# A change to a kernel

A Trainium2 kernel in raw Bass. Each change is traced through the code before it is run; then its result is given, and at the end why.

## The inputs

From the reference program:

~~~python
D_MODEL = 1024
BATCH = 1
SEQ = 512
DEPTH = 2
DEC_BATCH = 8
DEC_SEQ = 1
PAST_LEN = 4096
PAGE_SIZE = 128
N_MIXERS = 2
N_MLA_LAYERS = (DEPTH + 1) // 2
N_DIL_LAYERS = DEPTH // 2
MLA_HEADS = 16
MLA_NOPE = 64
MLA_ROPE = 32
MLA_VDIM = 64
MLA_Q_LORA = 384
MLA_KV_LORA = 256
ROPE_THETA = 10000.0
MLA_BLOCK_Q = 128
DIL_GROUPS = ((128, 1), (512, 4), (2048, 16))
DIL_HEADS = 8
DIL_HEAD_DIM = 64
D_FF = 4 * D_MODEL
EPS = 1e-6
NEG_INF = -1e30
kernel_name = "mla_dilated_swa_hybrid_step"
~~~

The reference program's inputs, by name, type and shape:

~~~text
x_prompt: float32 [1, 512, 1024]
x_sample: float32 [8, 1, 1024]
cache_mla_ckv: float32 [1, 320, 128, 256]
cache_mla_kpe: float32 [1, 320, 128, 32]
page_table: int32 [8, 32]
state_dil_kv_w128: float32 [1, 8, 128, 2, 8, 64]
state_dil_kv_w512: float32 [1, 8, 512, 2, 8, 64]
state_dil_kv_w2048: float32 [1, 8, 2048, 2, 8, 64]
mla_w_dq: float32 [1, 1024, 384]
mla_g_q: float32 [1, 384]
mla_w_uq: float32 [1, 384, 1536]
mla_w_dkv: float32 [1, 1024, 288]
mla_g_kv: float32 [1, 256]
mla_w_uk: float32 [1, 256, 16, 64]
mla_w_uv: float32 [1, 256, 16, 64]
mla_w_o: float32 [1, 1024, 1024]
dil_w_qkv: float32 [1, 1024, 4608]
dil_w_o: float32 [1, 512, 1024]
norm_mix: float32 [2, 1024]
norm_ffn: float32 [2, 1024]
ffn_w_up: float32 [2, 1024, 4096]
ffn_w_down: float32 [2, 4096, 1024]
norm_final: float32 [1024]
~~~

## The kernel

This version passes the check below. Parts that the changes do not touch are left out, as marked.

~~~python
from contextlib import ExitStack
import numpy as np
import concourse.bass as bass
from concourse import mybir
F32 = mybir.dt.float32
F32R = mybir.dt.float32r
I32 = mybir.dt.int32
ALU = mybir.AluOpType
ACT = mybir.ActivationFunctionType
AX = mybir.AxisListType.X
P = 128
NS = 8
NP = 512
T = NS + NP
# ... lines 15 to 19 left out
H, NOPE, ROPE, VD = 16, 64, 32, 64
# ... lines 21 to 26 left out
KC = 8
MC = 256
WC = KC * MC
NB_T = NP // P
# ... lines 31 to 38 left out
class View:
    def __init__(self):
        self.n, self.per, self.i = {}, {}, None
    def at(self, name, back=0):
        base = self.n.get(name, 0) - back
        if self.i is not None and self.per.get(name):
# ... lines 45 to 59 left out
def program(nc, io):
    with ExitStack() as ctx:
        def sb(name, shape, dt=F32, at=None):
            return (at or ctx).enter_context(nc.sbuf_tensor(name, shape, dt))
# ... lines 64 to 66 left out
        wraw = sb("wraw", [P, 2, WC])
        cx = ExitStack()
        wt = sb("wt", [P, 2, 2, WC], F32, cx)
        cx.close()
        cx = ExitStack()
# ... lines 72 to 74 left out
        whl = sb("whl", [P, 2, 2, WC], F32R)
        ident = sb("ident", [P, P])
# ... lines 77 to 87 left out
        den = sb("den", [P, 4])
# ... lines 89 to 97 left out
        cx = ExitStack()
        uT = sb("uT", [P, 16, 2, T], F32R, cx)
        hB = sb("hB", [P, EARLY, 2, T], F32R, cx)
        cx.close()
        cx = ExitStack()
        yn = sb("yn", [P, NB_T + 1, D], F32, cx)
        cx.close()
        cx = ExitStack()
        xin = sb("xin", [P, NB_T, D], F32, cx)
        xsin = sb("xsin", [NS, D], F32, cx)
        cx.close()
        cm = ExitStack()
        ckvT = sb("ckvT", [P, 2, T], F32, cm)
        kpeT = sb("kpeT", [P, T], F32, cm)
        qS = sb("qS", [96, H, NS], F32, cm)
        qpe = sb("qpe", [P, H, NS], F32, cm)
        oS = sb("oS", [P, DT, NS], F32, cm)
        olat = sb("olat", [P, 2, H, NS], F32, cm)
        cx = ExitStack()
# ... lines 117 to 125 stand in the diff
        natc = sb("natc", [P, NB_T + 1, KVL + ROPE], F32, cx2)
        cq = sb("cq", [P, 3, T], F32, cx2)
        cx2.close()
        cx2 = ExitStack()
        pr = sb("pr", [P, 3, 2, NP], F32, cx2)
        qh = sb("qh", [96, 4, T], F32, cx2)
        kh_rows = sb("kh_rows", [P, 4 * NP], F32, cx2)
        kh = kh_rows[0:96, :].rearrange("p (s n) -> p s n", s=4)
        rt = sb("rt", [96, 2, T], F32, cx2)
        cx2.close()
        cx.close()
        cx = ExitStack()
        gat = sb("gat", [P, GR, GW], F32, cx)
        mall = sb("mall", [32, 1], F32, cx)
        row_mask = sb("row_mask", [P, P // H], F32, cx)
        unit_max = sb("unit_max", [P, 1], F32, cx)
# ... lines 142 to 156 left out
        cx = ExitStack()
# ... lines 158 to 171 left out
        oFar = sb("oFar", [P, 4, NP], F32, cx)
# ... lines 173 to 177 left out
        cx = ExitStack()
        xg = sb("xg", [P, DT, T], F32, cx)
        cx.close()
        cx = ExitStack()
# ... lines 182 to 184 left out
        ps = ctx.enter_context(nc.psum_tensor("ps", [P, 8, 512], F32))
# ... lines 186 to 188 left out
        wuv = gat[:, 0, 0:2 * H * VD].rearrange("p (k m) -> p k m", k=2)
# ... lines 190 to 200 left out
        share = sq[:, 0, 0:2 * P].rearrange("p (k n) -> p k n", k=2)
        spread = rope[:, 0:4 * P]
        token_squares = [den[:, t:t + 1] for t in range(NB_T)] + [rden[0:NS, 0:1]]
        token_diag = [pr[:, 0, 0, t * P:(t + 1) * P] for t in range(NB_T)] + [pr[0:NS, 0, 1, 0:NS]]
        root_kv = kh_rows[:, 0:T]
        def turned(a, b0, n, c):
            if n == 1:
                return wt[:, a, b0 // 2, WC // 2 + (b0 % 2) * NP:WC // 2 + (b0 % 2 + 1) * NP][:, c]
            return wt[:, a, b0 // 2:(b0 + n) // 2, WC // 2:].rearrange("p l (b n) -> p l b n", b=2)[:, :, :, c]
# ... lines 210 to 230 left out
        def semaphore(name):
            return ctx.enter_context(nc.semaphore(name))
# ... lines 233 to 243 left out
        chunk_high = semaphore("chunk_high")
        chunk_low = semaphore("chunk_low")
        first_chunk_used = semaphore("first_chunk_used")
        tile_summed = semaphore("tile_summed")
        tile_taken = semaphore("tile_taken")
        tile_ready = semaphore("tile_ready")
        tile_high = semaphore("tile_high")
        tile_low = semaphore("tile_low")
        squares_ready = semaphore("squares_ready")
        squares_used = semaphore("squares_used")
        norm_squared = semaphore("norm_squared")
        squares_added = semaphore("squares_added")
        norm_high = semaphore("norm_high")
        norm_low = semaphore("norm_low")
        inverse_ready = semaphore("inverse_ready")
        root_ready = semaphore("root_ready")
# ... lines 260 to 266 stand in the diff
        turned_taken = semaphore("turned_taken")
        output_ready = semaphore("output_ready")
        reciprocal_ready = semaphore("reciprocal_ready")
        output_taken = semaphore("output_taken")
        dil_scored = [semaphore(f"dil_scored{i}") for i in range(2)]
        dil_biased = [semaphore(f"dil_biased{i}") for i in range(2)]
        dil_max_ready = semaphore("dil_max_ready")
        dil_exp = semaphore("dil_exp")
        dil_turned = semaphore("dil_turned")
        dil_turn_taken = semaphore("dil_turn_taken")
        dil_values_used = semaphore("dil_values_used")
        dil_out_taken = semaphore("dil_out_taken")
        stats_turned = semaphore("stats_turned")
        spread_in = semaphore("spread_in")
        peak_ready = semaphore("peak_ready")
        shares_exp = semaphore("shares_exp")
# ... lines 283 to 296 left out
        max_spread = semaphore("max_spread")
# ... lines 298 to 308 left out
        latent_ready = semaphore("latent_ready")
# ... lines 310 to 328 left out
        rows_stored = semaphore("rows_stored")
        states_copied = semaphore("states_copied")
        chunk_in = [semaphore(f"chunk_in{i}") for i in range(2)]
        nat_stored = [semaphore(f"nat_stored{i}") for i in range(2)]
        gather_in = [semaphore(f"gather_in{i}") for i in range(GR)]
        keyS_in = [semaphore(f"keyS_in{i}") for i in range(4)]
        valS_in = [semaphore(f"valS_in{i}") for i in range(8)]
        queries_in = [semaphore(f"queries_in{i}") for i in range(2)]
        def row0(gi, t):
            return t * P - (NP - min(GROUPS[gi][0], NP))
        def kept_tiles(gi):
            return [t for t in range(NB_T) if row0(gi, t) >= 0]
        NI = H // 2 * NB_T
        def turn_order():
            order = []
            for n in range(NI + 4):
                if n % NB_T == 2 and 6 <= n:
# ... lines 346 to 360 stand in the diff
        NATS = [(NAT_ROWS + 1) // 2, NAT_ROWS // 2]
        ST_V = sum(len(kept_tiles(gi)) for gi in range(3))
        QKV = [(gi, part_) for part_ in range(3) for gi in range(3)]
        KEY_TILES = [8 + 5 * gi + j // 2 for gi in range(3) for j in range(NS)]
        NEW_SCORES, MAX_TURN, MAX_SPREAD, SUM_SPREAD, VALUES = 24, 25, 26, 28, 28
        def units_after(tile):
            return sum(tile == t for t in (NEW_SCORES, MAX_TURN, MAX_SPREAD, SUM_SPREAD)) + (VALUES <= tile < VALUES + NS)
        def due(count):
            return not isinstance(count, int) or count > 0
        def full(slot):
            return [(lambda hl: whl[:, slot, hl, :], wraw[:, slot, :])]
        def narrow(slot):
            return [(lambda hl: whl[:, slot, hl, 0:KC * P], wraw[:, slot, 0:KC * P])]
        def swapped(out, raw, rope0):
            hr = ROPE // 2
            return [(lambda hl: out(hl)[..., P - ROPE - raw.shape[-1]:P - ROPE], raw),
# ... lines 377 to 386 left out
        KINDS = [full, rotary, full, narrow, full] + [pair] * (H // 2)
# ... lines 388 to 396 left out
        def _(pe):
            vw = View()
            def z_begin(u=None, every=False):
# ... lines 400 to 404 left out
                return vw.n.get("tile_summed", 0) % 4 if u is None else u
# ... lines 406 to 475 left out
            def token_total(u):
                pe.wait_ge(diag_ready, 1)
                c = 0
                for t in (NB_T, *range(NB_T)):
                    n = NS if t == NB_T else P
                    cuts = [0, HALF - c, n] if c < HALF < c + n else [0, n]
                    for k0, k1 in zip(cuts, cuts[1:]):
                        a, c0 = divmod(c + k0, HALF)
                        ins = pe.matmul(ps[:, 2 * u + a, c0:c0 + k1 - k0], ones[0:n, :], token_diag[t][:, k0:k1],
                                        start=True, stop=True, skip_group_check=True)
# ... lines 486 to 508 left out
            for f in range(DT):
                ins = pe.transpose(ps[:, 2 * u, f * NS:(f + 1) * NS], xsin[:, f * P:(f + 1) * P], ident[0:NS, 0:NS])
            z_end(ins)
            for t in range(NB_T):
                pe.wait_ge(tokens_in[t], 16)
                u = z_begin()
                for f in range(DT):
                    ins = pe.transpose(ps[:, 2 * u + f // 4, (f % 4) * P:(f % 4 + 1) * P], xin[:, t, f * P:(f + 1) * P], ident[:])
# ... lines 517 to 526 left out
            z_end(pe.transpose(ps[0:8, 2 * u, 0:NS * NG], ptf[:], ident[0:NS * NG, 0:NS * NG]))
            split_ready(2)
            slot = w_begin()
            hi, lo = wparts(slot, 0, 2, H * VD)
# ... lines 531 to 547 left out
            for t in range(NB_T + 1):
# ... lines 549 to 551 left out
                for k in range(2):
                    pe.transpose(ps[0:n, 2 * u, k * P:(k + 1) * P], ckvT[:, k, tok], ident[:])
                z_end(pe.transpose(ps[0:n, 2 * u, KVL:KVL + ROPE], kpeT[64:96, tok], ident[64:96, 64:96]))
# ... lines 555 to 574 left out
            def latent_queries(p):
                pe.wait_ge(wuk_in[p % 2], 16 * (p // 2 + 1))
                pe.wait_ge(queries_kept, 2 * (p + 1))
                for k in range(2):
                    for a in range(2):
                        h = 2 * p + a
                        ins = pe.matmul(ps[:, 6 + k, LQ + h * NS:LQ + (h + 1) * NS], wuk_pair(p)[:, a, k * P:(k + 1) * P],
                                        qS[0:NOPE, h, :], start=True, stop=True, skip_group_check=True)
                ins.then_inc(query_latents, 1)
            def new_scores():
                pe.wait_ge(new_products, 1)
                pe.wait_ge(output_taken, H // 2 - 1)
                for k in range(2):
                    pe.matmul(ps[:, 5, 0:P], ones[:], prod[:, k, :], start=(k == 0), stop=False)
                z_end(pe.matmul(ps[:, 5, 0:P], ones[64:96, :], prod[64:96, 2, :], start=False, stop=True))
            def scores(n):
# ... lines 591 to 596 stand in the diff
                    ins = pe.matmul(ps[:, 2 * (n % 2) + a, 0:(t + 1) * P], qh[:, h % 4, tok], kh[:, h % 4, 0:(t + 1) * P],
                                    start=True, stop=True)
                ins.then_inc(scores_ready, 1)
            def turn(n, a):
                t = n % NB_T
                pe.wait_ge(probs_ready, 2 * n + a + 1)
                earlier = turn_earlier(("probs", n, a))
                if earlier is not None:
                    pe.wait_ge(turned_taken, earlier + 1)
                bank = turn_bank(("probs", n, a))
                if bank == 5 and n >= NB_T and t == 1:
                    pe.wait_ge(output_taken, n // NB_T)
# ... lines 609 to 624 stand in the diff
                if p:
                    pe.wait_ge(output_taken, p)
                for b in range(NB_T):
                    for a in range(2):
                        h = 2 * p + a
                        ins = pe.matmul(ps[a * VD:(a + 1) * VD, 5, b * P:], v[:, b, h * VD:(h + 1) * VD], turned(a, b, 1, slice(b * P, NP)),
                                        start=(b == 0), stop=(b == NB_T - 1), skip_group_check=True)
                ins.then_inc(output_ready, 1)
            pe.wait_ge(tile_taken, vw.at("tile_summed"))
            for step in range(3):
                project(step)
            for n in range(NI + 3):
                p, t = n // NB_T, n % NB_T
                if t == 0 and n < NI:
                    pe.wait_ge(tile_taken, vw.at("tile_summed"))
                if n < NI:
                    scores(n)
                if n == 0:
                    latent_queries(0)
                if n == NI + 2:
                    pe.wait_ge(tile_taken, vw.at("tile_summed"))
                if t == 2 and p:
                    values(p - 1)
                    spread_den(p - 1)
                if 2 <= n < NI + 2:
                    turn(n - 2, 0)
                if t < 3 and n < NI - NB_T:
                    project(t)
                    if t == 2 and p == H // 2 - 2:
                        mark["projected"] = vw.at("tile_summed")
                if t == 3 and n < NI - NB_T:
                    pe.wait_ge(tile_taken, vw.at("tile_summed"))
                    latent_queries(p + 1)
                if n == NI - 1:
# ... lines 659 to 666 stand in the diff
                if k == 0:
                    pe.wait_ge(queries_spread, 2 * (b + 1))
                if u >= 2:
                    pe.wait_ge(keys_exp, u - 1)
                pe.wait_ge(keys_turned, 2 * u + 2)
                for j in range(9):
                    for g in range(2):
                        n = 2 * u + g
                        kt = KT[:, n % KR, 0:KPP * KVL].rearrange("p (s j q) -> p s j q", s=KPP, j=8)
                        moving = kt[:, :, j, :] if j < 8 else KT[:, n % KR, KPP * KVL:]
                        ins = pe.matmul(ps[64 * g:64 * g + 64, k, 0:UC], qbd[b % 2][:, j, :, :].rearrange("p q h -> p (q h)"), moving,
                                        start=(j == 0), stop=(j == 8), skip_group_check=True)
                ins.then_inc(unit_scored, 1)
            def spread_max(u):
                pe.wait_ge(unit_max_ready, u + 1)
                pe.matmul(ps[:, 2 + u % 2, 0:P // H], heads[:], max_rows[:, u % 2, :], start=True, stop=True,
                          skip_group_check=True).then_inc(max_spread, 1)
            def unit_values(u):
# ... lines 685 to 690 left out
                for c in range(2 * KPP):
                    r = 32 * (c % 4)
                    n = 2 * u + c // KPP
                    ins = pe.matmul(ps[r:r + 32, 4 + b % 2, k * KVL:(k + 1) * KVL], pfin[u % 2][:, c * 32:(c + 1) * 32],
                                    gat[:, n % GR, (c % KPP) * KVL:(c % KPP + 1) * KVL], start=(c < 4), stop=(c >= 2 * KPP - 4),
                                    skip_group_check=True)
                    if c % KPP == KPP - 1:
                        ins.then_inc(group_summed, 1)
            def sum_rows(b):
                pe.wait_ge(rows_ready, b + 1)
                for k in range(2):
                    ins = pe.matmul(ps[:, 2 + b % 2, 2 * P:2 * P + 1], heads[:], rowsw[:, b, k:k + 1], start=(k == 0), stop=(k == 1),
                                    skip_group_check=True)
                ins.then_inc(key_den_ready, 1)
            def turn_latent(b):
                pe.wait_ge(weights_ready, b + 1)
                pe.wait_ge(latent_copied, b + 1)
                for c in range(2):
                    for k in range(2):
                        pe.matmul(ps[:, 6 + b % 2, c * H:(c + 1) * H], latent[:, k * KVL + c * P:k * KVL + (c + 1) * P], pick[:, k, :],
                                  start=(k == 0), stop=(k == 1), skip_group_check=True)
                pe.matmul(ps[:, 6 + b % 2, 2 * H:3 * H], ones[0:H, :], dnew[:], start=True, stop=True,
                          skip_group_check=True).then_inc(latent_ready, 1)
# ... lines 714 to 726 left out
            for h in range(H):
                r = (h % 2) * VD
                for k in range(2):
                    ins = pe.matmul(ps[r:r + VD, 2 * u, (h // 2) * NS:(h // 2 + 1) * NS], wuv[:, k, h * VD:(h + 1) * VD],
                                    olat[:, k, h, :], start=(k == 0), stop=(k == 1), skip_group_check=True)
# ... lines 732 to 765 left out
            def to_rows(src, n, gi):
                u = z_begin()
                for f in range(4):
                    ins = pe.transpose(ps[0:n, 2 * u, f * P:(f + 1) * P], src(f), ident[:])
                z_end(ins)
                mark.setdefault("rows", []).append(vw.at("tile_summed"))
            mark["ffn0"] = vw.at("tile_summed")
            def sample_step(tile):
                if tile == NEW_SCORES:
                    pe.wait_ge(products_ready, 1)
                    u = z_begin()
                    for hp in range(2):
                        ins = pe.matmul(ps[:, 2 * u, hp * 96:(hp + 1) * 96], half[:, hp, :],
                                        prodS[:].rearrange("p g t b -> p (g t b)"), start=(hp == 0), stop=True,
                                        skip_group_check=True)
                    z_end(ins)
                if tile == MAX_TURN:
                    pe.wait_ge(sample_max_ready, 1)
                    u = z_begin()
                    z_end(pe.transpose(ps[0:64, 2 * u, 0:P], mS[:, 0, :], ident[:]))
# ... lines 786 to 794 left out
                if 0 <= b < NS:
# ... lines 796 to 798 left out
                    for gi in range(3):
                        n = 3 * b + gi
                        pe.wait_ge(valS_in[n % 8], 16 * (n // 8 + 1))
                        for f in range(4):
                            ins = pe.matmul(ps[:, 2 * u, f * GH:(f + 1) * GH], valS[n % 8][:, f * P:(f + 1) * P],
                                            sS[:, gi, b, :], start=(gi == 0 and f == 0), stop=(gi == 2), skip_group_check=True)
# ... lines 805 to 807 left out
            for p_, (gi, part_) in enumerate(QKV):
# ... lines 809 to 815 left out
                def get(f, c):
                    return tmp[:, f, c] if src is None else src[:, gi, f, c]
# ... lines 818 to 821 left out
            def d_scores(k):
                p, kind = dil_unit(k)
# ... lines 824 to 827 left out
                if kind == 0:
# ... lines 829 to 851 left out
            def d_turn(k, j):
# ... lines 853 to 856 left out
                for a in range(2):
                    for i in range(len(d_blocks(k, j))):
                        ins = pe.transpose(ps[:, 4 + n % 2, (2 * a + i) * P:(2 * a + i + 1) * P],
                                           sc[:, k % 3, a, (2 * j + i) * P:(2 * j + i + 1) * P], ident[:])
                ins.then_inc(dil_turned, 1)
            def d_values(k, j):
                p, kind = dil_unit(k)
# ... lines 864 to 867 left out
                for i, (g, t, kb, start, stop) in enumerate(d_blocks(k, j)):
                    for a in range(2):
                        h = 2 * p + a
                        ins = pe.matmul(ps[a * E:(a + 1) * E, 6 + kind, t * P:(t + 1) * P], dv[:, g, kb, h * E:(h + 1) * E],
                                        scT[:, n % 4, (2 * a + i) * P:(2 * a + i + 1) * P], start=start, stop=stop,
                                        skip_group_check=True)
                ins.then_inc(dil_values_used, 1)
            def turn_stats(n, src):
                for t in range(NB_T):
                    pe.matmul(ps[32 * t:32 * t + GH, 2 * n, 0:P], src[:, 0, t, :], ident[:], start=True, stop=True, skip_group_check=True)
                for b in range(NB_T):
                    for t in range(NB_T):
                        r = slice(32 * t, 32 * t + 32)
                        ins = pe.matmul(ps[32 * t:32 * t + GH, 2 * n + 1, b:P:NB_T], src[r, 1, b, :], ident[r, r], start=True, stop=True,
                                        skip_group_check=True)
# ... lines 883 to 900 left out
            for i in range(2):
                if i:
                    pe.wait_ge(dil_out_taken, DU)
                for p in (2 * i, 2 * i + 1):
                    for t in range(NB_T):
                        r = slice(32 * t, 32 * t + GH)
                        ins = pe.matmul(ps[:, 4 * i + t, (p % 2) * 2 * P:(p % 2 + 1) * 2 * P], spread[r, p * P:(p + 1) * P], share[r, :, :],
                                        start=True, stop=True, skip_group_check=True)
# ... lines 909 to 917 left out
            for t in range(NB_T + 1):
                tok = slice(0, P) if t == NB_T else slice(NS + t * P, NS + (t + 1) * P)
                ins = pe.matmul(ps[:, 0, t:t + 1], square_sum[:, tok], ones[:, 0:1], start=True, stop=True, skip_group_check=True)
            ins.then_inc(token_sums_ready, 1)
            pe.wait_ge(final_ready, DT)
            for t in FINAL:
# ... lines 924 to 930 left out
                for f in range(DT):
                    ins = pe.transpose(ps[0:n, 2 * u + f // 4, (f % 4) * P:(f % 4 + 1) * P], xg[:, f, tok], ident[:])
                ins.then_inc(rows_turned, 1)
        @block.sync
        def _(sp):
# ... lines 936 to 961 left out
            copies = list(state_copies())
            def copy_some(n):
                for _ in range(n):
                    if copied[0] < len(copies):
                        dst, src = copies[copied[0]]
                        sp.dma_start(dst, src).then_inc(states_copied, 16)
                        copied[0] += 1
            sp.dma_start(ident[:], io["ident"]).then_inc(ident_in, 16)
            chunk((0, (KC, MC), wsrc(io["w_dkv"], 0, KC, 0, MC)))
            for t in range(NB_T):
                sp.dma_start(xin[:, t, :], io["xp"][t * P:(t + 1) * P, :]).then_inc(tokens_in[t], 16)
                if t == 0:
                    sp.dma_start(xsin[:], io["xs"]).then_inc(samples_in, 16)
            sp.dma_start(ones[:], io["ones"]).then_inc(constants_in, 16)
            sp.dma_start(gains[:], io["gains"]).then_inc(constants_in, 16)
            chunk((0, (KC, ROPE), wsrc(io["w_dkv"], 0, KC, KVL, ROPE)))
# ... lines 978 to 984 stand in the diff
            chunk((0, (KC, P), wsrc(io["w_dq"], 0, KC, MC, P)))
            chunk((0, (2, H * VD), wsrc(io["w_uv"], 0, 2, 0, H * VD)))
            hd = 2 * (NOPE + ROPE)
            def load_wuk(p):
                if p >= 2:
                    sp.wait_ge(query_latents, p - 1)
                sp.dma_start(wuk_pair(p), io["w_ukT"].rearrange("p (h c) -> p h c", h=H)[:, 2 * p:2 * p + 2, :]).then_inc(
                    wuk_in[p % 2], 16)
            for j in range(H // 2):
                chunk((0, (3, hd), wsrc(io["w_uq"], 0, 3, j * hd, hd)),
                      (3 * hd, (2, P), wsrc(io["w_uk"], 0, 2, j * P, P)))
                if j == 1:
                    sp.wait_ge(tile_taken, mark["latents"])
                    sp.dma_start(io["ckv_p"].rearrange("(t p) c -> p t c", p=P), natc[:, 0:NB_T, 0:KVL]).then_inc(latents_stored, 16)
                    sp.dma_start(io["kpe_p"].rearrange("(t p) c -> p t c", p=P), natc[:, 0:NB_T, KVL:]).then_inc(latents_stored, 16)
# ... lines 1000 to 1008 left out
            sp.dma_start(wuv, wsrc(io["w_uv"], 0, 2, 0, H * VD)).then_inc(wuv_in, 16)
# ... lines 1010 to 1022 left out
            def store_nat(slot, *pairs):
                sp.wait_ge(tile_taken, mark["rows"].pop(0))
                for dst, src in pairs:
                    sp.dma_start(dst, src).then_inc(rows_stored if slot is None else nat_stored[slot], 16)
            ce = GH * E
            stored = [0]
            def store_part(gi, part_):
# ... lines 1030 to 1039 left out
                for t in (range(NB_T) if part_ == 2 else []):
                    rows_ = slice(t, NP, NB_T) if gi else slice(row0(gi, t), row0(gi, t) + P)
                    store_nat(None, *([(io["dp"][gi][rows_, ce:2 * ce], dv[:, gi, t, :])]
# ... lines 1043 to 1050 left out
            def load_queries(i):
# ... lines 1052 to 1055 left out
                sp.dma_start(queryS[i % 2], io["q_scr"][i:i + 1, :].to_broadcast([P, 4 * ce]).rearrange(
# ... lines 1057 to 1115 left out
        def _(dve):
# ... lines 1117 to 1120 left out
            def z_take(u=None):
                u = vw.n.get("tile_summed", 0) % 4 if u is None else u
# ... lines 1123 to 1170 left out
            for t in range(NB_T + 1):
                n = NS if t == NB_T else P
                ins = dve.tensor_scalar(token_diag[t], ident[0:n, 0:n], token_squares[t], None, ALU.mult)
# ... lines 1174 to 1240 left out
            def new_products_out():
                dve.wait_ge(query_latents, H // 2)
                for k in range(2):
                    dve.tensor_tensor(prod[:, k, :].rearrange("p (h b) -> p h b", h=H),
                                      ps[:, 6 + k, LQ:].rearrange("p (h b) -> p h b", h=H),
                                      ckvT[:, k:k + 1, 0:NS].to_broadcast([P, H, NS]), ALU.mult)
                dve.tensor_tensor(prod[64:96, 2, :].rearrange("p (h b) -> p h b", h=H), qS[64:96, :, :],
                                  kpeT[64:96, 0:NS].rearrange("p (o b) -> p o b", o=1).to_broadcast([32, H, NS]),
# ... lines 1249 to 1256 left out
            def new_bias():
                dve.tensor_reduce(row_mask[:], ident[:].rearrange("p (r h) -> p r h", h=H), AX, ALU.add)
                z_take(3)
                new_all = prod[:, 0, :].rearrange("p (b h) -> p b h", b=NS)
                link(dve.tensor_tensor(new_all, ps[:, 5, 0:P].rearrange("p (h b) -> p b h", h=H),
                                       heads[:, 0:H].rearrange("p (o h) -> p o h", o=1).to_broadcast([P, NS, H]), ALU.mult))
# ... lines 1263 to 1271 left out
            for n in range(NI + 3):
                p, t = n // NB_T, n % NB_T
                if n < NI:
# ... lines 1275 to 1277 left out
                    link(dve.tensor_tensor(d, d, causal[:].rearrange("p (o k) -> p o k", o=1).to_broadcast([P, 2, P]), ALU.add))
                    link(dve.tensor_reduce(mxs[:, s_], ps[:, s_, 0:(t + 1) * P], AX, ALU.max))
                    dve.tensor_scalar(nbs[:, s_], mxs[:, s_], -MLA_SCALE, None, ALU.mult).then_inc(max_ready, 1)
                if t == 1 and p:
                    dve.wait_ge(probs_ready, 2 * NB_T * p)
                    dve.reciprocal(rdens[:], dens[:, (p - 1) % 2, :]).then_inc(reciprocal_ready, 1)
                if t == 2 and p:
                    dve.wait_ge(output_ready, p)
                    if n >= NI:
# ... lines 1287 to 1290 left out
                    dve.wait_ge(turned_taken, TURN["share", p - 1, 0] + 1)
                    s_ = slot_begin()
                    dve.tensor_tensor(tmp[:, s_, NS:], ps[:, 5, :], shareP[:], ALU.mult).then_inc(output_taken, 1)
                if t < 3 and n < NI - NB_T:
                    projected(p + 1, t)
                if n == NI - 3:
                    new_products_out()
                if NI - 2 <= n < NI + 2:
                    copy_queries(n - (NI - 2))
                if n == NI:
# ... lines 1301 to 1413 left out
            def sample_step(tile):
# ... lines 1415 to 1417 left out
                if tile == NEW_SCORES:
# ... lines 1419 to 1424 left out
                    for g in range(3):
                        ins = dve.tensor_tensor(sS[:, g, :, :], sS[:, g, :, :],
                                                sdist[:, g * GH:(g + 1) * GH].rearrange("p (o h) -> p o h", o=1).to_broadcast([P, NS, GH]),
# ... lines 1428 to 1436 left out
                if tile == MAX_TURN:
# ... lines 1438 to 1440 left out
                    dve.tensor_scalar(mS[0:64, 1, :], ident[0:64, 0:64], mxs[0:64, 0:1], None, ALU.mult).then_inc(sample_max_known, 1)
# ... lines 1442 to 1493 left out
            def d_max(k):
                p, kind = dil_unit(k)
                if k >= 3:
                    dve.wait_ge(dil_turned, 4 * (k - 2))
                w = 7 * P if kind == 0 else 8 * P
                for a in range(2):
# ... lines 1500 to 1502 left out
                    if kind == 0:
                        dve.scalar_tensor_tensor(out=sc[:, k % 3, a, 0:w], in0=dist[:, 0:w], scalar=slope, in1=flat_[:, 0:w],
                                                 op0=ALU.mult, op1=ALU.add).then_inc(dil_biased[a], 1)
                    else:
                        four = lambda x: x.rearrange("p (b n) -> p b n", b=NB_T)
                        dve.scalar_tensor_tensor(out=four(sc[:, k % 3, a, :]),
                                                 in0=dist[:, 7 * P:].rearrange("p (o n) -> p o n", o=1).to_broadcast([P, NB_T, 2 * P]),
                                                 scalar=slope, in1=four(flat_), op0=ALU.mult, op1=ALU.add).then_inc(dil_biased[a], 1)
                for a in range(2):
                    h = 2 * p + a
                    dve.wait_ge(dil_biased[a], k + 1)
                    if kind == 0:
# ... lines 1515 to 1519 left out
                dve.tensor_scalar(nb[:, k % 3, :, :], top[:, kind, :, 2 * p:2 * p + 2], -DIL_SCALE, None,
                                  ALU.mult).then_inc(dil_max_ready, 1)
            def d_out(k):
                p, kind = dil_unit(k)
                dve.wait_ge(dil_values_used, 4 * (k + 1))
                if kind:
# ... lines 1526 to 1538 left out
            def share_exponents():
# ... lines 1540 to 1542 left out
                for kind in range(2):
                    ins = dve.tensor_tensor(share[:, kind, :], ps[:, kind, 0:P], peak, ALU.subtract)
                ins.then_inc(peak_ready, 1)
            def shares():
                dve.wait_ge(shares_exp, 1)
                dve.wait_ge(stats_turned, 2)
                dve.tensor_tensor(whole_den, share[:, 0, :], ps[:, 2, 0:P], ALU.mult)
                link(dve.tensor_tensor(far_den, share[:, 1, :], ps[:, 3, 0:P], ALU.mult))
                link(dve.tensor_tensor(whole_den, whole_den, far_den, ALU.add))
                link(dve.reciprocal(peak, whole_den))
                for kind in range(2):
                    ins = dve.tensor_tensor(share[:, kind, :], share[:, kind, :], peak, ALU.mult)
# ... lines 1555 to 1569 left out
            for p in range(4):
                dve.wait_ge(shares_spread, NB_T * (p // 2 + 1))
                part_of = lambda kind: ps[:, 4 * (p // 2):4 * (p // 2) + 4, (2 * (p % 2) + kind) * P:(2 * (p % 2) + kind + 1) * P]
# ... lines 1573 to 1602 left out
        def _(act):
            vw = View()
            landed = [0, 0]
            def split_w(z=True):
                c = vw.n.get("w", 0)
                kind = KINDS[c] if vw.i is None and c < len(KINDS) else full
# ... lines 1609 to 1612 left out
                vw.tick(f"chunk_in{slot}", PIECES[kind])
                n = vw.at(f"chunk_in{slot}")
                act.wait_ge(chunk_in[slot], n * 16)
                for dst, src in kind(slot):
                    ins = act.activation(dst(0), src, ACT.Copy)
                ins.then_inc(chunk_high, 1)
            def split(dst, src, z=False):
# ... lines 1620 to 1624 left out
                act.activation(dst, src, ACT.Copy).then_inc(tile_high, 1)
# ... lines 1626 to 1639 left out
            def norm_hi(f, g, h):
                act.activation(h(f, 0), xT[:, f, :], ACT.Copy, scale=gains[:, g + f:g + f + 1]).then_inc(norm_high, 1)
# ... lines 1642 to 1673 left out
            for f in range(3):
                g = 5 * DT + f
                act.activation(cqH[:, f, 0, :], cq[:, f, :], ACT.Copy, scale=gains[:, g:g + 1]).then_inc(cq_high, 1)
            for f in range(3):
                if f < 2:
                    act.wait_ge(squares_used, 1)
                else:
                    act.wait_ge(squares_used, 2)
                act.activation(sq[:, f % 2, :], cq[:, f, :], ACT.Square).then_inc(squares_ready, 1)
            split_w()
            root()
            vw.tick("tile_summed", 3 + NB_T)
            split_w()
            vw.tick("tile_summed", NB_T + 1)
            vw.tick("tile_summed", 3)
            split_w()
            act.wait_ge(latents_stored, 4 * 16)
            def taken(item):
                act.wait_ge(turned_ready, TURN[item] + 1)
            def probs(n, a):
                p, t = n // NB_T, n % NB_T
                act.wait_ge(max_ready, n + 1)
                if n >= 3:
                    act.wait_ge(turned_ready, TURN["probs", n - 3, a] + 1)
                act.activation(pr[:, n % 3, a, 0:(t + 1) * P], ps[:, 2 * (n % 2) + a, 0:(t + 1) * P], ACT.Exp,
                               bias=nbs[:, 2 * (n % 2) + a:2 * (n % 2) + a + 1], scale=MLA_SCALE,
                               accum_out=dens[:, p % 2, 2 * t + a:2 * t + a + 1]).then_inc(probs_ready, 1)
            def keep(n, a):
                p, t = n // NB_T, n % NB_T
                taken(("probs", n, a))
                if p:
                    act.wait_ge(output_ready, p)
                c = slice(t * P, (t + 1) * P)
                rows_ = ps[:, turn_bank(("probs", n, a)), 0:(t + 1) * P].rearrange("p (b c) -> p b c", b=t + 1)
                if t % 2 == 0:
                    ins = act.activation(turned(a, t, 1, c), rows_[:, t, :], ACT.Copy)
                if t:
                    m = (t + 1) // 2 * 2
                    ins = act.activation(turned(a, 0, m, c), rows_[:, 0:m, :].rearrange("p (l b) c -> p l b c", b=2), ACT.Copy)
                ins.then_inc(turned_taken, 1)
            def copy_queries(i):
                act.wait_ge(new_products, 1)
                for q in (0, 1):
                    ins = act.activation(qrep[32 * i:32 * i + 32, q::4, :, :].rearrange("p j h b -> p j (h b)"),
                                         ps[32 * q:32 * q + 32, 6:8, LQ:], ACT.Copy)
                if i == 3:
                    ins.then_inc(query_copied, 1)
            for n in range(NI + 4):
                p, t = n // NB_T, n % NB_T
                if 1 <= n <= NI:
                    probs(n - 1, 0)
                if t == 2 and p:
# ... lines 1726 to 1732 stand in the diff
                    probs(n - 1, 1)
                if 2 <= n < NI + 2:
# ... lines 1735 to 1743 stand in the diff
                    vw.tick("a")
                    act.activation(hA[:, p - 1, 0, NS:], tmp[:, n_, NS:], ACT.Copy).then_inc(tile_high, 1)
                if t == 3 and n < NI - NB_T:
                    vw.tick("tile_summed", 3)
                    if p < H // 2 - 3:
                        split_w()
            vw.tick("tile_summed")
            act.wait_ge(queries_cleared, 1)
            act.wait_ge(query_copied, 2)
            def spread_queries(b, part_):
                for i in (2 * part_, 2 * part_ + 1):
                    r = slice(32 * i, 32 * i + 32)
                    c = slice(H * (i // 2), H * (i // 2 + 1))
                    act.activation(qbd[b % 2][r, 0:8, i % 2, c], qrep[r, :, :, b], ACT.Copy)
                    ins = act.activation(qbd[b % 2][r, 8, i % 2, c], qpe[r, :, b], ACT.Copy)
                ins.then_inc(queries_spread, 1)
# ... lines 1760 to 1764 left out
            def place_probs(u):
# ... lines 1766 to 1768 left out
                for g in range(2):
                    for q in range(2):
                        dst = pfin[u % 2][64 * q:64 * q + 64, :].rearrange("p (g s h) -> p g s h", g=2, s=KPP)[:, g, :, 0:H]
                        src = pturn[u % 2][64 * g:64 * g + 64, :].rearrange("p (s h) -> p s h", s=KPP)[:, :, H * q:H * (q + 1)]
                        ins = act.activation(dst, src, ACT.Copy)
# ... lines 1774 to 1777 left out
            def latent_copy(b):
# ... lines 1779 to 1781 left out
                act.activation(latent, ps[:, 4 + b % 2, :], ACT.Copy).then_inc(latent_copied, 1)
# ... lines 1783 to 1815 left out
            def mlp(last=False):
                vw.tick("tile_summed")
                root()
                for hf in range(2):
# ... lines 1820 to 1836 left out
                    for m in range(4):
# ... lines 1838 to 1842 left out
                        for f in (2 * m, 2 * m + 1):
# ... lines 1844 to 1846 left out
                            else:
                                act.activation(xg[:, f, :], xT[:, f, :], ACT.Copy,
# ... lines 1849 to 1865 left out
            def d_exp(k, i):
                p, kind = dil_unit(k)
                if i == 0:
                    act.wait_ge(dil_max_ready, k + 1)
                t = i if kind else FIRST[i]
                c = slice(i * 256, i * 256 + (P if kind == 0 and t == 0 else 256))
                for a in range(2):
                    h = 2 * p + a
                    act.activation(sc[:, k % 3, a, c], sc[:, k % 3, a, c], ACT.Exp, bias=nb[:, k % 3, t, a:a + 1],
                                   scale=DIL_SCALE, accum_out=total[:, kind, t, h:h + 1]).then_inc(dil_exp, 1)
            def d_taken(k, j):
# ... lines 1877 to 1882 left out
                act.activation(two(scT[:, n % 4, :]), two(ps[:, 4 + n % 2, :]), ACT.Copy).then_inc(dil_turn_taken, 1)
            def share_exp():
                act.wait_ge(peak_ready, 1)
                act.activation(share, share, ACT.Exp, scale=DIL_SCALE).then_inc(shares_exp, 1)
# ... lines 1887 to 1907 left out
            for i, t in enumerate(FINAL):
                if t in (1, 3):
                    act.wait_ge(rows_turned, i + 1)
                    act.activation(yn[:, t, :].rearrange("p (a n) -> p a n", a=2), ps[:, 2 * FINAL_UNIT[t]:2 * FINAL_UNIT[t] + 2, :],
                                   ACT.Copy, scale=token_root[:, t:t + 1]).then_inc(rows_copied_act, 1)
        @block.gpsimd
        def _(pool):
# ... lines 1915 to 1917 left out
            def split_w():
                c = vw.n.get("w", 0)
                kind = KINDS[c] if vw.i is None and c < len(KINDS) else full
                pool.wait_ge(chunk_high, vw.tick("w"))
                for dst, src in kind(c % 2):
# ... lines 1923 to 1952 left out
            pool.wait_ge(output_ready, H // 2)
# ... lines 1954 to 1987 left out
def constants():
    half = ROPE // 2
    inv = np.float32(10000.0) ** (-np.arange(half, dtype=np.float32) / np.float32(half))
    pos = np.concatenate([np.full(NS, PAST), np.arange(NP)]).astype(np.float32)
    ang = (pos[:, None] * inv[None, :].astype(np.float32)).astype(np.float32).T
    rope = np.zeros((P, T), np.float32)
    rope[64:96] = np.concatenate([np.cos(ang), np.cos(ang)])
    rope[96:128] = np.concatenate([-np.sin(ang), np.sin(ang)])
    i = np.arange(P)
    causal = np.where(i[None, :] <= i[:, None], 0.0, 10 * NEG).astype(np.float32)
    far = -NEG * 256
    dd = i[:, None] - i[None, :]
    table = lambda ok, value: np.where(ok, value, far)
    before, here = table(dd <= 0, dd + P), table(dd >= 0, dd)
    blocks = [before, here] * 3 + [here, table(dd >= 0, 4 * dd), table((dd >= 0) & (dd % 4 == 0), 4 * dd)]
    slopes = 2.0 ** -(np.arange(1, GH + 1))
    sd = np.concatenate([-(d * (P - i))[:, None] * slopes[None, :] / DIL_SCALE for _, d in GROUPS], 1)
    halves = np.zeros((P, 2, P), np.float32)
    halves[0:64, 0], halves[64:, 1] = 1, 1
    return {
        "ident": np.eye(P, dtype=np.float32), "ones": np.ones((P, P), np.float32), "rope": rope, "causal": causal,
        "dist": np.concatenate(blocks, 1).astype(np.float32), "sdist": sd.astype(np.float32),
# ... lines 2010 to 2016 stand in the diff
def kernel(**inputs):
    import concourse.bacc as bacc
    from concourse.bass_utils import run_bass_kernel_spmd
    a = {k: np.asarray(x) for k, x in inputs.items()}
    columns = lambda x: x.reshape(-1, P).T
    arrays = {
        "xp": a["x_prompt"].reshape(NP, D), "xs": a["x_sample"].reshape(NS, D),
        "ckv_pool": a["cache_mla_ckv"].reshape(-1, KPP * KVL), "kpe_pool": a["cache_mla_kpe"].reshape(-1, KPP * ROPE),
        "pt": a["page_table"].reshape(NS * NG, 8),
        "state0": a["state_dil_kv_w128"].reshape(NS, -1, 2 * GH * E),
        "state1": a["state_dil_kv_w512"].reshape(NS, -1, 2 * GH * E),
        "state2": a["state_dil_kv_w2048"].reshape(NS, -1, 2 * GH * E),
        "w_dq": a["mla_w_dq"][0], "w_uq": a["mla_w_uq"][0], "w_dkv": a["mla_w_dkv"][0],
        "w_uk": a["mla_w_uk"].reshape(KVL, H * NOPE),
        "w_ukT": a["mla_w_uk"].reshape(KVL, H, NOPE).transpose(2, 1, 0).reshape(NOPE, H * KVL), "w_uv": a["mla_w_uv"].reshape(KVL, H * VD),
        "w_omla": a["mla_w_o"][0], "w_qkv": a["dil_w_qkv"][0], "w_odil": a["dil_w_o"][0],
        "w_up": a["ffn_w_up"], "w_down": a["ffn_w_down"],
        "gains": np.concatenate([columns(x) for x in (
# ... lines 2035 to 2037 left out
    outs = {"yp": (NP, D), "ys": (NS, D), "ckv_p": (NP, KVL), "kpe_p": (NP, ROPE), "ckv_s": (NS, KVL), "kpe_s": (NS, ROPE)}
    for gi, (w, d) in enumerate(GROUPS):
        outs[f"dp{gi}"] = (min(w, NP), 2 * GH * E)
        outs[f"ds{gi}"] = (NS, min(w, PAST + 1), 2 * GH * E)
    nc = bacc.Bacc("TRN2", target_bir_lowering=False, num_devices=1)
    io, feed = {}, {}
    for name, x in arrays.items():
        x = np.ascontiguousarray(x)
        feed[f"in_{name}"] = x
        io[name] = nc.dram_tensor(f"in_{name}", x.shape, mybir.dt.from_np(x.dtype), kind="ExternalInput").ap()
    for name, shape in outs.items():
        io[name] = nc.dram_tensor(f"out_{name}", shape, F32, kind="ExternalOutput").ap()
    io["q_scr"] = nc.dram_tensor("q_scratch", (6, 4 * GH * E), F32, kind="Internal").ap()
# ... lines 2051 to 2056 left out
    return (
        r("yp", 1, NP, D), r("ys", NS, 1, D), r("ckv_p", 1, 1, NP, KVL), r("kpe_p", 1, 1, NP, ROPE),
        r("ckv_s", 1, NS, 1, KVL), r("kpe_s", 1, NS, 1, ROPE),
        *[r(f"dp{g}", 1, 1, min(w, NP), 2, GH, E) for g, (w, d) in enumerate(GROUPS)],
        *[r(f"ds{g}", 1, NS, min(w, PAST + 1), 2, GH, E) for g, (w, d) in enumerate(GROUPS)],
    )
~~~

## The check

Each version is built for the chip and then run in the instruction-level simulator with its race detector on. The run must end, and the outputs must be finite and agree with the reference within bounds. A version can fail by a data race, a semaphore race, a deadlock, NaN or inf, wrong values, a read of memory that it has not written, or a refusal by the build. The simulator fills memory that was never written with NaN and refuses most reads of bytes that still belong to an earlier tile.

## Change 1, to the kernel above

~~~diff
--- before.py
+++ after.py
@@ -117,9 +117,7 @@
         ckvH = sb("ckvH", [P, 2, 2, T], F32R, cx)
         cqH = sb("cqH", [P, 3, 2, T], F32R, cx)
         v = sb("v", [P, NB_T, H * VD], F32, cx)
-        pick8 = sb("pick8", [8, NP], F32, cx)
         shareP = sb("shareP", [P, NP], F32, cx)
-        rdenT = sb("rdenT", [8, P], F32, cx)
         dens = sb("dens", [P, 2, 8], F32, cx)
         rdens = sb("rdens", [P, 8], F32, cx)
         cx2 = ExitStack()
@@ -260,7 +258,6 @@
         pages_ready = semaphore("pages_ready")
         scores_ready = semaphore("scores_ready")
         max_ready = semaphore("max_ready")
-        share_table_in = semaphore("share_table_in")
         exponents_ready = semaphore("exponents_ready")
         probs_ready = semaphore("probs_ready")
         turned_ready = semaphore("turned_ready")
@@ -346,15 +343,17 @@
                     order.append(("share", n // NB_T - 1, 0))
                 if 2 <= n < NI + 2:
                     order += [("probs", n - 2, 0), ("probs", n - 2, 1)]
-                if n % NB_T == 1 and n >= 5:
-                    order.append(("den", n // NB_T - 1, 0))
             return order
         TURN = {item: i for i, item in enumerate(turn_order())}
         def turn_bank(item):
             kind, n, a = item
-            if kind == "probs" and n >= NI - 2:
+            if kind == "share":
+                return 8
+            if n >= NI - 2:
                 return 2 * (n % 2) + a
-            return 5 if kind == "probs" and a and n % NB_T and n < NI - NB_T else 4
+            return 5 if a and n % NB_T and n < NI - NB_T else 4
+        def spread_half(t, a):
+            return ps[a * VD:(a + 1) * VD, 2 + t // 2, (2 + t % 2) * P:(3 + t % 2) * P]
         def turn_earlier(item):
             return max((i for other, i in TURN.items() if i < TURN[item] and turn_bank(other) == turn_bank(item)), default=None)
         NAT_ROWS = sum(3 + len(kept_tiles(gi)) for gi in range(3))
@@ -591,6 +590,8 @@
                 p, t = n // NB_T, n % NB_T
                 if n >= 2:
                     pe.wait_ge(probs_ready, 2 * (n - 1))
+                if p and t == 3:
+                    pe.wait_ge(turned_taken, TURN["share", p - 1, 0] + 1)
                 tok = slice(NS + t * P, NS + (t + 1) * P)
                 for a in range(2):
                     h = 2 * p + a
@@ -609,16 +610,12 @@
                 for b in range(t + 1):
                     ins = pe.transpose(ps[:, bank, b * P:(b + 1) * P], pr[:, n % 3, a, b * P:(b + 1) * P], ident[:])
                 ins.then_inc(turned_ready, 1)
-            def turn_den(p):
+            def spread_den(p):
                 pe.wait_ge(reciprocal_ready, p + 1)
-                pe.wait_ge(turned_taken, turn_earlier(("den", p, 0)) + 1)
-                pe.transpose(ps[0:8, 4, 0:P], rdens[:], ident[:]).then_inc(turned_ready, 1)
-            def spread_den(p):
-                pe.wait_ge(share_table_in, 16)
-                pe.wait_ge(turned_taken, turn_earlier(("share", p, 0)) + 1)
                 for t in range(NB_T):
-                    ins = pe.matmul(ps[:, 4, t * P:(t + 1) * P], pick8[:, t * P:(t + 1) * P], rdenT[:], start=True, stop=True,
-                                    skip_group_check=True)
+                    for a in range(2):
+                        ins = pe.matmul(spread_half(t, a), rdens[:, 2 * t + a:2 * t + a + 1].to_broadcast([P, VD]), ident[:],
+                                        start=True, stop=True, skip_group_check=True)
                 ins.then_inc(turned_ready, 1)
             def values(p):
                 pe.wait_ge(turned_taken, TURN["probs", NB_T * p + NB_T - 1, 1] + 1)
@@ -659,8 +656,6 @@
                     new_scores()
                 if 2 <= n < NI + 2:
                     turn(n - 2, 1)
-                if t == 1 and p:
-                    turn_den(p - 1)
             pe.wait_ge(tile_taken, vw.at("tile_summed"))
             def unit_scores(u):
                 b, k = u // 2, u % 2
@@ -978,7 +973,6 @@
             for dst, name in ((rope, "rope"), (causal, "causal"), (dist, "dist"), (sdist, "sdist"), (heads, "heads"),
                               (sel, "sel"), (poff, "poff")):
                 sp.dma_start(dst[:], io[name]).then_inc(tables_in, 16)
-            sp.dma_start(pick8[:], io["pick8"]).then_inc(share_table_in, 16)
             sp.dma_start(half[:], io["half"].rearrange("p (a b) -> p a b", a=2)).then_inc(tables_in, 16)
             sp.dma_start(pti[:], io["pt"]).then_inc(pages_in, 16)
             chunk((0, (KC, MC), wsrc(io["w_dq"], 0, KC, 0, MC)))
@@ -1726,7 +1720,7 @@
                     taken(("share", p - 1, 0))
                     if p >= 2:
                         act.wait_ge(output_taken, p - 1)
-                    act.activation(shareP[:], ps[:, 4, :], ACT.Copy).then_inc(turned_taken, 1)
+                    act.activation(shareP[:].rearrange("p (a n) -> p a n", a=2), ps[:, 2:4, 2 * P:], ACT.Copy).then_inc(turned_taken, 1)
                 if 2 <= n < NI + 2:
                     keep(n - 2, 0)
                 if 1 <= n <= NI:
@@ -1735,9 +1729,6 @@
                     keep(n - 2, 1)
                 if NI - 2 <= n < NI + 2:
                     copy_queries(n - (NI - 2))
-                if t == 1 and p:
-                    taken(("den", p - 1, 0))
-                    act.activation(rdenT[:], ps[0:8, 4, 0:P], ACT.Copy).then_inc(turned_taken, 1)
                 if t == 2 and p:
                     act.wait_ge(output_taken, p)
                     n_ = vw.n.get("a", 0) % 4
@@ -2010,7 +2001,6 @@
         "half": halves.reshape(P, 2 * P),
         "spread": (np.arange(4 * P)[None, :] // E == i[:, None] % 32).astype(np.float32),
         "heads": (i[:, None] % H == i[None, :] % H).astype(np.float32),
-        "pick8": (i[:8, None] == 2 * (np.arange(NP)[None, :] // P) + np.arange(NP)[None, :] % P // VD).astype(np.float32),
         "sel": (i[None, :] // 16 == np.arange(8)[:, None]).astype(np.float32),
         "poff": (i % 16).astype(np.float32)[:, None],
     }
~~~

### Trace

1. Hunks in order.
- SBUF: `pick8` and `rdenT` go; `shareP`, `dens` and `rdens` stay.
- Semaphore `share_table_in` goes.
- `turn_order` loses "den". `turn_bank` gives "share" the key 8. `spread_half(t, a)` names banks 2 and 3, columns 256 to 511, 64 partitions per `a`.
- `scores` gains a `turned_taken` wait at `t == 3`.
- `turn_den` goes. `spread_den` becomes eight matmuls from broadcast columns of `rdens` against `ident`.
- The `turn_den` call goes.
- The `pick8` load goes.
- ACT copies `shareP` from `ps[:, 2:4, 2 * P:]`.
- ACT loses the `rdenT` copy.
- The `pick8` constant goes.

2. Removed names. The printed uses of `pick8`, `rdenT` and `share_table_in` all go together: allocation, load, wait, read and constant. SBUF use shrinks. `constants()` and the load lose the same key. No remaining printed line names them.

3. Values and operands. For t, a the stationary operand is `rdens[:, 2 * t + a:2 * t + a + 1].to_broadcast([P, VD])`, [128, 64] with free step 0; the moving operand is `ident[:]`, [128, 128]; the output is [64, 128]. Since a matmul is `lhsT.T @ rhs`, output[m, q] = rdens[q, 2t+a]. `probs` accumulates denominators at `2 * t + a`, so the column is right.
Output starts are partitions 0 and 64, legal column tiles. t = 0, 1 land in bank 2 at columns 256 and 384; t = 2, 3 land in bank 3. The source `ps[:, 2:4, 2 * P:]` is [128, 2, 256], and `shareP` viewed as `p (a n)` with a=2 is the same, so token block t lands at columns t*128. The step of 0 is on a free dimension, with partitions still in dim 0. Both operands are F32. No fault in the arithmetic.

4. Counts of `turned_ready` and `turned_taken`. At n = 6, `turn_order` gives share 0, then probs (4, 0), (4, 1). PE at n = 6 runs `values(0)`, `spread_den(0)`, `turn(4, 0)`, later `turn(4, 1)`. ACT at n = 6 copies the share, then `keep(4, 0)`, then `keep(4, 1)`. All three orders agree. At n = 34 (NI = 32) only share 7 is issued; `range(NI + 3)` on PE includes 34 and ACT's `range(NI + 4)` includes it. Removing the den item from all sides keeps the indices aligned.

5. Does the added score wait deadlock? At n = 7, PE waits for share 0's copy. That copy follows `spread_den(0)`, already issued at n = 6, and needs no work from scores(7). For p = 2 ACT also needs `output_taken` 1, which DVE raises at its own n = 6 after `output_ready` 1. No cycle appears. The wait protects columns 256 to 511 of banks 2 and 3, which scores at t = 3 overwrites in full. That hazard closes.

6. Is `rdens` overwritten while PE reads it? The next reciprocal waits for `probs_ready` at `2 * NB_T * p`. For share 0 (PE n = 6) the next reciprocal is at DVE n = 9 and waits for 16, thus for probs 7, which needs scores(7), issued after `spread_den(0)` and behind the wait on its copy. Closed.
The read after write is covered by `pe.wait_ge(reciprocal_ready, p + 1)`.

7. The last share. `turn(30, a)` uses banks 0 and 1, `turn(31, a)` banks 2 and 3 with columns 0 to 511. `spread_den(7)` at n = 34 writes banks 2 and 3. Ahead of it `values(7)` waits for `turned_taken` through `TURN["probs", 31, 1] + 1`, so both keeps of 31 have finished reading. Closed for the final trip. Later users of banks 2 and 3, such as `spread_max`, wait for `unit_max_ready`, whose producer lines are left out.

8. A middle trip: who else uses banks 2 and 3 when `spread_den` writes? Take p = 1, n = 6. `scores(5)` filled banks 2 and 3, columns 0 to 255, in all partitions. The new writes are at columns 256 to 511. The bytes are disjoint, but the Trainium skill (PSUM) says that a TensorE write and a ScalarE or VectorE access in one bank and quadrant collide even at disjoint columns, and asks for guards by bank × quadrant. So the reads of scores(5) must be ordered before `spread_den(0)` or after it.

9. DVE's reads of scores(5). DVE at n = 5 adds the mask, reduces the maximum through `link(...)`, raises `max_ready`, then at `t == 1` does the reciprocal that raises `reciprocal_ready` to 1. The reduction feeds `nbs` and precedes the reciprocal on the same engine, and PE waits for that reciprocal. DVE is ordered before the write.

10. ACT's read of bank 3. At ACT n = 6 the order is `probs(5, 0)`, `taken(("share", 0, 0))`, the share copy, `keep(4, 0)`, `probs(5, 1)`. `probs(5, 1)` reads bank 3 after `taken`, which waits for the spread matmuls to complete. Ordered, by being after.

11. ACT's read of bank 2. `probs(5, 0)` reads `ps[:, 2, 0:256]` before `taken`. Its start needs `max_ready` 6. Does any PE wait before `spread_den(0)` cover its completion, `probs_ready` 11?
- `scores(6)` waits for `probs_ready` 2 * 5 = 10, which is probs(4, 1).
- `values(0)` waits for `turned_taken` through keep(3, 1), which ACT does at n = 5, before `probs(5, 0)`.
- `spread_den(0)` waits for `reciprocal_ready` 1. That reciprocal waited for `probs_ready` 8 only and follows `max_ready` 6 on DVE.
- `turn(4, 0)` comes later and needs only 9.
- `project(1)` at n = 5 has its own waits in left-out lines; the printed ones concern `tile_taken`.
None reaches 11. The reverse order is not there either, since ACT's `taken` stands behind `probs(5, 0)`.

12. Can they really meet? `max_ready` 6 releases the exponential, and the reciprocal follows at once on DVE because `probs_ready` 8 was already required by `scores(5)`. If PE has finished `values(0)`, its first spread matmul into bank 2 can start while ACT is still reading 256 columns of bank 2, same quadrants. If PE is still in `values(0)`, the exponential likely ends first. Overlap depends on schedule, but the missing edge exists at n = 6, 10, ..., 30. At n = 34 there are no scores and step 7 closes it.

13. Did the earlier form need this? The old `spread_den` wrote bank 4 after `turn_earlier(("share", p, 0))`, so the bank's previous reader was finished. Elsewhere `latent_queries(p + 1)` is preceded by a `tile_taken` wait before it writes banks 6 and 7 at `LQ`. The new placement has no such edge for `probs(4p + 1, 0)`.

14. Weighing. Values, counts, operands and the deadlock question close. The remaining fault is the unordered pair in bank 2: PE's `spread_half(0, 0)` write against ACT's exponential of `scores(4p + 1)`, first at n = 6. The bytes are disjoint, so a check by bytes alone would let it through, as would a check by time if `values` always delays PE enough. A check by bank and ordering reports a PSUM bank conflict. The forecast is a data race, with doubt about the granularity of detection.

Verdict before the run: it fails with a data race (chance of passing: 38 in 100).

### Result

The version failed with a data race.

~~~text
PsumBankConflict: PSUM bank conflict (core 0): PE WRITE(ps) and the earlier Activation READ(ps) both use PSUM bank 2, partitions 0-31, and nothing orders them: the earlier instruction is Activation instruction #70 and engine PE is only synchronized with Activation instructions through #69.
Prior Instruction I-11096 : ACT Activation wait:S[turned_ready]>=5 out=[dt.float32@pr_set+2048:[[3072, 128], [1, 256]], dt.float32@dens_set+10:[[16, 128], [1, 1]]] in=[dt.float32@ps_set+1024:[[4096, 128], [1, 256]], dt.float32@nbs_set+2:[[4, 128], [1, 1]], 0.10206207261596575, 0] func=ActivationFunctionType.Exp  update:S[probs_ready]++1
Current Instruction I-727 :  PE Matmult wait:S[reciprocal_ready]>=1 out=[dt.float32@ps_set+1280:[[4096, 64], [1, 128]]] in=[dt.float32@ident_set:[[128, 128], [1, 128]], dt.float32@rdens_set:[[8, 128], [0, 64]]] start_tensor_calc=True stop_tensor_calc=True tile_size=(128, 64) tile_position=(0, 0) 
~~~

## Trying a fix

Step 11 found it: `probs(5, 0)`, Activation #70, reads bank 2 and raises `probs_ready` to 11, while I-727, the first matmul of `spread_den(0)`, is ordered only through #69. The repair must wait for 8 * (p + 1) + 3, except at p = 7, where no such score unit exists.

~~~diff
--- before.py
+++ after.py
@@ -613,4 +613,6 @@
             def spread_den(p):
                 pe.wait_ge(reciprocal_ready, p + 1)
+                if p < H // 2 - 1:
+                    pe.wait_ge(probs_ready, 2 * NB_T * (p + 1) + 3)
                 for t in range(NB_T):
                     for a in range(2):
~~~

Count 11 at p = 0 is `probs(5, 0)`, which ACT issues before `taken(("share", 0, 0))`, so no cycle forms; the last guarded count is 59 of 64. `probs(5, 1)` stays behind the spread matmuls, so bank 3 is ordered too. At p = 7 `values(7)` already waits for both keeps of unit 31. The remaining risk is a conflict in banks 2 and 3 with a left-out line, which looks unlikely. Chance of passing: 88 in 100.

The patched version passed the check.

The pass confirms that one guarded wait supplies the missing order for every `spread_den` that has a following score unit, without a deadlock. It cures the fault and keeps the whole change. It gives up the freedom to start those matmuls beside the exponential in bank 2. Left-out lines were called unlikely to conflict, and the run reported none; the patched version was not run on a chip.

## Why change 1 failed

The deciding rule is the bank × quadrant guard that step 8 takes from the Trainium skill's PSUM page. Before the change the spread wrote bank 4, which no score uses, and `turn_earlier(("share", p, 0))` ordered it after that bank's previous reader. By that page a real overlap raises `PSUM_COLLISION` and can give the reader wrong data, so a chip is exposed on schedules that overlap.

The trace in hindsight. The forecast was right, and steps 8 and 11 decided it. Step 11 left `project(1)` open because its lines are left out; the message settles that they supply no sufficient edge. Step 12's "likely ends first" was a guess about timing, which no run shows. Step 14's doubt about granularity is settled: the checker judges by bank and partitions and asks for an order, although the bytes are disjoint. The patched version's pass bears out that this edge was the one missing. It also agrees with step 5 that the wait added in `scores` causes no deadlock.

To carry over. When a PE result moves to a PSUM bank that other engines also access, even to columns they do not touch, check that every ScalarE and VectorE access to that bank × quadrant is ordered against the new write, not just accesses to the same columns.
